# A change to a kernel

A Trainium2 kernel in raw Bass. Each change is traced through the code before it is run; then its result is given, and at the end why.

## The inputs

From the reference program:

~~~python
D_MODEL = 1024
BATCH = 1
SEQ = 256
DEPTH = 2
N_META = 16
D_RNN = D_MODEL
LRU_HEADS = 16
LRU_HEAD_DIM = D_RNN // LRU_HEADS
CONV_A = 4
LRU_C = 8.0
D_CONV = D_MODEL
CONV_B = 3
N_GROUPS = 4
EXPERTS_PER_GROUP = 8
N_EXPERTS = N_GROUPS * EXPERTS_PER_GROUP
TOP_K = 2
D_EXPERT = D_MODEL // 2
BLK = 128
N_MIXERS = 2
N_A_LAYERS = (DEPTH + 1) // 2
N_B_LAYERS = DEPTH // 2
ALPHA = (2.0 * DEPTH) ** 0.25
BETA = (8.0 * DEPTH) ** -0.25
LN_EPS = 1e-5
SSM_GROUP = 16
N_GROUPS_2 = D_MODEL // SSM_GROUP
SSM_STATE = 64
DT_MIN = 1e-3
DT_MAX = 1e-1
N_HEADS = 8
QK_NOPE = 128
QK_ROPE = 64
V_HEAD = 128
Q_LORA = 384
KV_LORA = 256
ROPE_THETA = 10000.0
Q_BLOCK = 128
SM_SCALE = (QK_NOPE + QK_ROPE) ** -0.5
NEG_INF = -1e30
D_FF = 4 * D_MODEL
N_A_LAYERS_2 = DEPTH // 2
N_B_LAYERS_2 = DEPTH - N_A_LAYERS_2
DN_ALPHA = (2 * DEPTH) ** 0.25
DN_BETA = (8 * DEPTH) ** -0.25
RMS_EPS = 1e-6
_drawn_inputs = setup_inputs
def setup_inputs(seed=0):
    out = dict(first_inputs(seed))
    for name, value in second_inputs(seed + 1).items():
        if name != "x":
            out[name + "_2"] = value
    return out
def setup_inputs(seed=0):
    import zlib
    import numpy as np
    out = dict(_drawn_inputs(seed))
    spreads = {}
    factors = {'lru_conv_b': 3.752,
     'lru_b_a': 8.0,
     'lru_b_i': 8.0,
     'moe_b_group': 8.0,
     'moe_b_expert': 7.02,
     'ssm_lam_re_2': 64.0,
     'ssm_lam_im_2': 45.768,
     'ssm_log_dt_2': 46.848,
     'ssm_b_re_2': 63.936,
     'ssm_b_im_2': 64.0,
     'ssm_c_re_2': 64.0,
     'ssm_c_im_2': 64.0,
     'kv_norm_g_2': 8.0,
     'q_norm_g_2': 8.0}
    for name, (base, spread) in spreads.items():
        noise = np.random.default_rng([zlib.crc32(name.encode()), seed]).standard_normal(out[name].shape)
        drawn = base * np.exp(spread * noise) if base else spread * noise
        out[name] = __import__('jax').numpy.asarray(drawn.astype(out[name].dtype))
    for name, factor in factors.items():
        out[name] = (out[name] * factor).astype(out[name].dtype)
    return out
~~~

## The kernel

This version passes the check below. Parts that the changes do not touch are left out, as marked.

~~~python
from contextlib import ExitStack
import math
import numpy as np
import concourse.bass as bass
from concourse import mybir
F32 = mybir.dt.float32
I32 = mybir.dt.int32
U32 = mybir.dt.uint32
ALU = mybir.AluOpType
ACT = mybir.ActivationFunctionType
AX = mybir.AxisListType
P = 128
D = 1024
DC = D // P
NMETA = 16
# ... lines 16 to 21 left out
NG, EPG = 4, 8
NE = NG * EPG
DE = D // 2
CAP = 32
ROUND_ROWS = NE * CAP
MAX_ROUNDS = -(-T // CAP)
# ... lines 28 to 34 left out
HEADS, NOPE, ROPE, VH = 8, 128, 64, 128
QL, KVL = 384, 256
SM_SCALE = (NOPE + ROPE) ** -0.5
# ... lines 38 to 45 left out
def first_and_second_block(nc, a, out):
    xs_dram = nc.dram_tensor("expert_rows_in", [MAX_ROUNDS * ROUND_ROWS, D], F32).ap()
    ys_dram = nc.dram_tensor("expert_rows_out", [MAX_ROUNDS * ROUND_ROWS, D], F32).ap()
    rot_dram = nc.dram_tensor("s5_rotations", [4, P, SLOT], F32).ap()
    ctx = ExitStack()
    with ctx:
        def sb(name, shape, dt=F32):
            return ctx.enter_context(nc.sbuf_tensor(name, shape, dt))
        ln_blocks = {"mix0": [0, 1, 2], "ffn0": [0, 1, 2], "mix1": [1, 2], "ffn1": [1, 2],
                     "s5": [1, 2], "mlp0": [1, 2], "mla": [1, 2], "mlp1": [1, 2]}
        ln_order = list(ln_blocks)
        shared, base = {}, {}
        def share(kind, counts):
            total = 0
            for name, n in counts:
                shared[name], base[name] = kind, total
                total += n
        for kind in ("var", "sd", "normed"):
            share(kind, [(f"{n}_{kind}", len(b)) for n, b in ln_blocks.items()])
        for kind in ("turned", "hT"):
            share(kind, [(f"x_{kind}", 6)] + [(f"{n}_{kind}", 2 * len(b)) for n, b in ln_blocks.items()])
        share("mixed", [(f"{n}_mixed", len(b)) for n, b in ln_blocks.items() if not n.startswith("ffn")])
        share("piece", [(f"{n}_piece", 7 if n.startswith("mlp") else 1) for n in ln_blocks if not n.startswith("ffn")])
# ... lines 69 to 79 stand in the diff
        share("dve_constants", [(n, 1) for n in ("par_ready", "lam", "soft", "p_half", "p_theta", "s5_coef", "s5_bb",
                                                 "maps_ready", "angles")])
        share("act_constants", [("lam_exp", 1), ("p_dt", 1), ("p_tanh", 1), ("p_sin", 4), ("s5_ncre", 1), ("a_tab", 3),
                                ("latent_rms", 2), ("ckvT", 1), ("cqT_a", 2), ("cqT", 1)])
        share("pe_constants", [("par_turned", 1), ("s5_coef_turned", 1), ("s5_bb_turned", 1), ("ckv_turned", 1),
                               ("cq_turned", 1), ("qr_turned", 2), ("kr_turned", 1)])
        share("evacuated", [("lru_evac", 16), ("sc_cg_out", 8), ("s5_g", 8), ("glu_sig", 8)])
        share("left_ready", [("lru_z", 8), ("sc_z", 8), ("s5_y", 8), ("glu_done", 8), ("oT", 8)])
        share("gated", [("lru_conv", 8), ("sc_gated", 8), ("s5_rotated", ST)])
        share("projected", [("lru_proj", 16), ("sc_cg", 8), ("glu_proj", 8)])
        share("projected_2", [("lru_gated", 8), ("sc_v", 8), ("s5_bu", ST), ("scores", 2 * HEADS)])
        share("projected_3", [("sc_bg", 8), ("s5_summed", ST), ("weighed", HEADS)])
        sems = {}
        def S(name):
            name = shared.get(name, name)
            if name not in sems:
                sems[name] = nc.alloc_semaphore(name)
            return sems[name]
        def nth(name, count):
            return S(name), base.get(name, 0) + count
# ... lines 100 to 104 left out
        rowb = sb("rowb", [P, D])
# ... lines 106 to 108 left out
        before = sb("before", [P, P])
        par = sb("par", [P, DC, 12])
        w_route = sb("w_route", [P, 2, DC, NG + NE])
        b_route = sb("b_route", [1, 2, NG + NE])
        iota_e = sb("iota_e", [P, NE])
# ... lines 114 to 119 left out
        gates = sb("gates", [P, 3, 2])
# ... lines 121 to 126 left out
        tmps = [tmp_a[:, :], multi[:, 2048:3072]]
        gain_bc, bias_bc = multi[:, 0:1024], multi[:, 1024:2048]
        xs_in = [multi[:, 256 * b:256 * b + 256] for b in range(2)]
        xT = [multi[:, 512 + 256 * b:768 + 256 * b].rearrange("p (k s) -> p k s", k=DC) for b in range(2)]
# ... lines 131 to 133 left out
        y_out = [multi[:, 1792 + 256 * b:2048 + 256 * b] for b in range(2)]
# ... lines 135 to 143 left out
        for i, (n, c0) in enumerate((("lru_x0", D), ("lru_x1", D + 512), ("lru_y0", 0), ("lru_y1", 512))):
            add(n, cols(lw, c0, 512), ("lru_proj", 4 * i + 4))
        def add_rows(prefix, w, pieces, stage, blocks):
            for j in range(pieces):
                over = (f"{stage}_mixed", blocks) if j == pieces - 1 else (f"{stage}_piece", j + 1)
# ... lines 149 to 164 left out
        def add_mlp(layer):
            for j in range(8):
                add(f"ff1_{layer}_{j}", cols(a["w_ff1_2"][layer], 512 * j, 512), (f"ff_proj{layer}", 4 * j + 4))
            add_rows(f"ff2_{layer}_", a["w_ff2_2"][layer], 8, f"mlp{layer}", 2)
        add_mlp(0)
        add("kv_a", cols(a["kv_w_a_2"], 0, KVL + ROPE), ("latent", 2))
# ... lines 171 to 181 left out
        for name, _, over in plan:
            if name.startswith("experts"):
# ... lines 184 to 193 left out
                turns = [t + NE // 2 for t in turns]
                for b in range(2):
                    for kind, s in order[b]:
                        holder[s] = (("down" if kind == "down" else "gate_up") + name[-1], NE - 1 + b)
# ... lines 198 to 203 left out
        def slot_wait(eng, name):
            eng.wait_ge(loaded[place[name]], 16 * (turn[name] + 1))
        def slot_view(name, k, n):
            return ring[:, place[name], 0:k * n].rearrange("p (k n) -> p k n", k=k)
        def region(start, *shape):
            n = 1
            for x in shape:
                n *= x
            v = work[:, start:start + n]
            if len(shape) == 2:
                return v.rearrange("p (a b) -> p a b", a=shape[0])
            if len(shape) == 3:
                return v.rearrange("p (a b c) -> p a b c", a=shape[0], b=shape[1])
            return v
# ... lines 218 to 228 left out
        sc_cv = [region(520 + 260 * b, TC) for b in range(2)]
        sc_a = region(1040, SEQ)
        sc_z = region(1300, DC, SEQ)
        early_rows = [region(1024 * i, 1024) for i in range(2)]
# ... lines 233 to 238 stand in the diff
        s5_t2 = region(10260, 1024)
        rot_k = region(10260, 4, SEQ)
        iota_t = region(11284, SEQ)
        s5_y = region(0, DC, SEQ)
# ... lines 243 to 248 left out
        s5_q1 = [t[:, 512 * b:512 * b + 512].rearrange("p (a n) -> p a n", a=2)
                 for t in (work[:, 9216:10240], rowb) for b in range(2)]
# ... lines 251 to 260 left out
        ckv = region(9472, 2, KVL + ROPE)
        cq = region(10112, 2, QL)
        ckvT = region(10880, KVL // P, SEQ)
        cqT = region(11392, QL // P, SEQ)
        cos_t = region(12160, 2, ROPE // 2)
        sin_t = region(12224, 2, ROPE // 2)
        ang = region(12288, 2, ROPE // 2)
        angk = region(12352, 2, ROPE // 2)
        qr_in = region(12416, HEADS, ROPE)
        qr_rot = region(12928, HEADS, ROPE)
        kr_rot = region(13440, 2, ROPE)
        prob = [region(13568 + 256 * b, SEQ) for b in range(2)] + [region(12416 + 256 * b, SEQ) for b in range(2)]
        probT = [region(14080 + 256 * b, 2, P) for b in range(2)]
        sq_sum = region(14592, 64)
        rope_u = region(14656, 512)
        pos_i = sb("pos_i", [P, 2], I32)
        pos_f = sb("pos_f", [P, 2])
        inv_f = region(15168, ROPE // 2)
        g_kv = region(15200, KVL)
        g_q = region(15456, QL)
        qr_rot_b = [qr_rot, qr_in]
        kr2 = region(15840, 2, 2, ROPE)
# ... lines 283 to 296 left out
        def _(sp):
            def slot_free(when):
                if when:
                    sp.wait_ge(*nth(when[0], when[1]))
            def load_experts(l, name):
                order, before_ = expert_at[name]
                w = {"gate": a["moe_w_gate"][l], "up": a["moe_w_up"][l], "down": a["moe_w_down"][l]}
                def load_pair(e, step, first):
                    for b in range(2):
                        for kind, s in order[b]:
                            src = w[kind][e + b]
                            if kind == "down":
                                src = src.rearrange("(q p) n -> p q n", p=P)
                                dst = ring[:, s, :].rearrange("p (q n) -> p q n", q=4)
                            else:
                                src = src.rearrange("(p k) n -> p (k n)", k=DC)
                                dst = ring[:, s, :]
                            if first:
                                slot_free(free_when[name][s])
                            else:
                                sp.wait_ge(*nth(("down" if kind == "down" else "gate_up") + str(l), step * 2 + (b - 1)))
                            sp.dma_start(dst, src).then_inc(loaded[s], 16)
                load_pair(0, 0, True)
                with sp.Fori(1, NE // 2) as step:
                    load_pair(step * 2, step, False)
                sp.wait_ge(*nth(f"rounds_known{l}", 1))
                rounds = sp.value_load(rounds_i[0:1, l:l + 1], min_val=1, max_val=MAX_ROUNDS)
                with sp.If(rounds > 1):
                    sp.wait_ge(*nth(f"down{l}", NE))
                    with sp.Fori(1, rounds) as r:
                        with sp.Fori(0, NE) as e:
                            n = (r - 1) * NE + e
                            sp.wait_ge(*nth(f"more_ready{l}", n + 1))
                            for kind, s in (("gate", 0), ("up", 1), ("down", 2)):
                                src = w[kind][e]
                                if kind == "down":
                                    src = src.rearrange("(q p) n -> p q n", p=P)
                                    dst = ring[:, s, :].rearrange("p (q n) -> p q n", q=4)
                                else:
                                    src = src.rearrange("(p k) n -> p (k n)", k=DC)
                                    dst = ring[:, s, :]
                                sp.dma_start(dst, src).then_inc(S(f"more_loaded{l}"), 16)
                        sp.wait_ge(*nth(f"more_used{l}", r * NE))
                        sp.sem_inc(S("more_rounds"), 1)
                sp.end_ifs()
            for b, (t0, n) in enumerate(BLOCKS):
                src = a["meta_tokens"] if b == 0 else a["x"][0, t0 - NMETA:t0 - NMETA + n, :]
                sp.dma_start(hres[0:n, b, :], src).then_inc(S(f"x_loaded{b}"), 16)
# ... lines 345 to 347 left out
            for src, n in vec:
                sp.dma_start(rowb[r:r + n, :], src).then_inc(S("vectors_loaded"), 16)
                r += n
            for i, w in enumerate((a["lru_w_a"][0], a["lru_w_i"][0])):
                for j in range(2):
                    sp.dma_start(w_gates[64 * j:64 * j + 64, i],
                                   w.rearrange("(m j) d e -> j d m e", j=2)[j]).then_inc(S("gates_loaded"), 16)
            names = [entry[0] for entry in plan]
            after_experts = {names[names.index(f"experts{l}") + 4]: l for l in range(2)}
            for name, src, _ in plan:
                if name in ("experts0", "experts1"):
# ... lines 359 to 365 stand in the diff
                    for b in range(2):
                        sp.wait_ge(*nth(f"rot_stored{b}", 16 * (int(name[-1]) + 1)))
                n = 1
                for x in src.shape[1:]:
                    n *= x
                dst = ring[:, s, 0:n]
                if len(src.shape) == 3:
                    dst = dst.rearrange("p (k n) -> p k n", k=src.shape[1])
                sp.dma_start(dst, src).then_inc(loaded[s], 16)
            for b in (1, 2):
                sp.wait_ge(*nth("mlp1_normed", b))
                t0 = BLOCKS[b][0] - NMETA
                sp.dma_start(out[0, t0:t0 + P, :], hres[:, b, :]).then_inc(S("stored"), 16)
            sp.wait_ge(*nth("stored", 32))
        @block.gpsimd
        def _(pool):
            step = [0]
            def link(ins):
                step[0] += 1
                ins.then_inc(S("pool_step"), 1)
                pool.wait_ge(*nth("pool_step", step[0]))
# ... lines 387 to 389 left out
            for l in range(2):
                pool.dma_start(w_route[:, l, :, 0:NG],
                               a["moe_w_group"][l].rearrange("(p k) n -> p k n", k=DC)).then_inc(S("route_loaded"), 16)
                pool.dma_start(w_route[:, l, :, NG:NG + NE],
                               a["moe_w_expert"][l].rearrange("(p k) n -> p k n", k=DC)).then_inc(S("route_loaded"), 16)
                pool.dma_start(b_route[0:1, l, 0:NG], a["moe_b_group"][l:l + 1, :]).then_inc(S("route_loaded"), 16)
                pool.dma_start(b_route[0:1, l, NG:NG + NE],
# ... lines 397 to 402 left out
            nc.gpsimd.iota(iota_e[:, :], pattern=[[1, NE]], base=0, channel_multiplier=0,
                           allow_small_or_imprecise_dtypes=True).then_inc(S("consts"), 1)
            nc.gpsimd.iota(marks[:, :], pattern=[[CAP, MAX_ROUNDS - 1]], base=CAP, channel_multiplier=0,
                           allow_small_or_imprecise_dtypes=True).then_inc(S("consts"), 1)
            nc.gpsimd.iota(int_p[:, 0:1], pattern=[[0, 1]], base=0, channel_multiplier=1).then_inc(S("consts"), 1)
            def broadcast_rows(n):
                g, b = ln_rows[n]
                i = ln_order.index(n)
                if i > 0:
                    prev = ln_order[i - 1]
                    pool.wait_ge(*nth(f"{prev}_normed", len(ln_blocks[prev])))
                rows_at = (gain_bc, bias_bc)
                if n.startswith("ffn"):
                    rows_at = early_rows
                else:
                    for dst, src in ((gain_bc, g), (bias_bc, b)):
                        pool.dma_start(dst[0:1, :], src).then_inc(S("rows_loaded"), 16)
                pool.wait_ge(*nth("rows_loaded", 32 * (i + 1)))
                for dst, src in zip((gain_bc, bias_bc), rows_at):
                    nc.gpsimd.partition_broadcast(dst, src[0:1, :], P).then_inc(S("rows_ready"), 1)
            def rows_of(dram, r0, n):
                return dram[bass.ds(r0, n), :]
            def load_s5():
                for i, src in enumerate((a["ssm_lam_re_2"][0], a["ssm_lam_im_2"][0])):
                    pool.dma_start(pre[0:SG, i, :], src).then_inc(S("s5_loaded"), 16)
                pool.dma_start(pre[0:SG, 2, 0:1], a["ssm_log_dt_2"][0].rearrange("(g o) -> g o", o=1)).then_inc(S("s5_loaded"), 16)
                for dst, src in ((s5_br, a["ssm_b_re_2"][0]), (s5_bi, a["ssm_b_im_2"][0])):
                    pool.dma_start(dst[0:SS, :].rearrange("p (g c) -> p g c", c=SC),
                                   src.rearrange("g p c -> p g c")).then_inc(S("s5_loaded"), 16)
                for i, src in enumerate((a["ssm_c_re_2"][0], a["ssm_c_im_2"][0])):
                    pool.dma_start(s5_c[:, i], src.rearrange("(m q) c p -> (q c) m p", q=8)).then_inc(S("s5_loaded"), 16)
                nc.gpsimd.iota(iota_t, pattern=[[1, SEQ]], base=0, channel_multiplier=0,
                               allow_small_or_imprecise_dtypes=True).then_inc(S("iota_t"), 1)
            def moe(l):
                blocks = ln_blocks[f"ffn{l}"]
                nb = len(blocks)
                def scatter(signal):
                    for i, b in enumerate(blocks):
                        n = BLOCKS[b][1]
                        for k in range(2):
                            pool.indirect_dma_start(
                                out=xs_dram, out_offset=bass.IndirectOffsetOnAxis(ap=slots_u[0:n, i, k:k + 1], axis=0),
# ... lines 445 to 448 left out
                scatter(f"scattered{l}")
                if l == 0:
                    load_s5()
                for dst, src in zip(early_rows, ln_rows[f"ffn{l}"]):
                    pool.dma_start(dst[0:1, :], src).then_inc(S("rows_loaded"), 16)
# ... lines 454 to 467 stand in the diff
                    pool.wait_ge(*nth(f"more_zero{l}", 1))
                    with pool.Fori(1, rounds) as r:
                        for c in range(ROUND_ROWS // P):
                            pool.dma_start(rows_of(xs_dram, r * ROUND_ROWS + c * P, P), rowb[:, :])\
                                .then_inc(S(f"more_zeroed{l}"), 16)
                        pool.wait_ge(*nth(f"more_zeroed{l}", r * (16 * (ROUND_ROWS // P))))
                    with pool.Fori(1, MAX_ROUNDS) as r:
                        for c in range(ROUND_ROWS // P):
                            pool.dma_start(rows_of(ys_dram, r * ROUND_ROWS + c * P, P), rowb[:, :])\
                                .then_inc(S(f"more_cleared{l}"), 16)
                        pool.wait_ge(*nth(f"more_cleared{l}", r * (16 * (ROUND_ROWS // P))))
                    scatter(f"more_scattered{l}")
                    pool.wait_ge(*nth(f"more_scattered{l}", 32 * nb))
                    with pool.Fori(1, rounds) as r:
                        with pool.Fori(0, NE) as e:
                            n = (r - 1) * NE + e
                            row0 = r * ROUND_ROWS + e * CAP
                            for q in range(1):
                                pool.dma_start(xs_in[0], rows_of(xs_dram, row0, CAP).rearrange("s (q c) -> (s q) c", q=4))\
                                    .then_inc(S(f"more_xs{l}"), 16)
# ... lines 488 to 515 stand in the diff
            for c in range(ROUND_ROWS // P):
                pool.dma_start(xs_dram[P * c:P * c + P, :], rowb[:, :]).then_inc(S("rows_zeroed"), 16)
            moe(0)
            broadcast_rows("mix1")
            for g in range(8):
# ... lines 521 to 524 left out
            broadcast_rows("s5")
# ... lines 526 to 545 left out
            broadcast_rows("mlp0")
            broadcast_rows("mla")
# ... lines 548 to 551 left out
            for dst, src, n in ((inv_f, a["inv_freq"], ROPE // 2), (g_kv, a["kv_norm_g_2"], KVL), (g_q, a["q_norm_g_2"][0], QL)):
                pool.dma_start(dst[0:1, :], src.rearrange("(o n) -> o n", o=1)).then_inc(S("attn_rows"), 16)
            pool.wait_ge(*nth("attn_rows", 48))
            for dst in (inv_f, g_kv, g_q):
                nc.gpsimd.partition_broadcast(dst, dst[0:1, :], P).then_inc(S("attn_bc"), 1)
            broadcast_rows("mlp1")
        @block.tensor
        def _(pe):
            def transposes(n, blocks, hold, src=None, width=4):
                for i, b in enumerate(blocks):
                    m = BLOCKS[b][1]
                    pe.wait_ge(*nth(hold, i + 1)) if hold else pe.wait_ge(*nth(f"x_loaded{b}", 16))
                    for h in range(2):
                        j = 2 * i + h
                        if j >= 2:
                            pe.wait_ge(*nth(f"{n}_hT", j - 1))
                        for c in range(4):
                            mm = pe.transpose(ps[:, j % 2, c * P:c * P + m], hres[0:m, b, (4 * h + c) * P:(4 * h + c + 1) * P],
                                              ident[0:m, 0:m])
                        mm.then_inc(S(f"{n}_turned"), 1)
            def project(name, c, bank, t0, n, sem_):
                w = slot_view(name, DC, 512)
                for k in range(DC):
                    mm = pe.matmul(ps[:, bank, 0:n], w[:, k, P * c:P * c + P], hT[:, k, t0:t0 + n],
                                   start=(k == 0), stop=(k == DC - 1))
                mm.then_inc(S(sem_), 1)
            def rows_out(n, blocks, pieces, left, t_off):
# ... lines 579 to 589 left out
                for p_ in range(last - 1):
                    slot_wait(pe, pieces[p_])
                    for b in blocks:
                        mm = piece(p_, b)
                    mm.then_inc(S(f"{n}_piece"), 1)
                for b in blocks:
                    slot_wait(pe, pieces[last - 1])
                    mm = piece(last - 1, b)
                    if b == blocks[-1]:
                        mm.then_inc(S(f"{n}_piece"), 1)
                    slot_wait(pe, pieces[last])
                    piece(last, b).then_inc(S(f"{n}_mixed"), 1)
            def gate_up(eng, x, b, bank, g):
                gu = ring[:, g:g + 2, :].rearrange("p u (k n) -> p k u n", k=DC)
                for k in range(DC):
                    for q in range(4):
                        mm = pe.matmul(ps[32 * q:32 * q + 32, bank, 0:256].rearrange("p (u n) -> p u n", u=2),
                                       x[:, k, :], gu[:, k, :, P * q:P * q + P], start=(k == 0), stop=(k == DC - 1))
                return mm
            def down(hT_, bank, s):
                w = ring[:, s, :].rearrange("p (k n) -> p k n", k=4)
                for k in range(4):
                    for q in range(4):
                        mm = pe.matmul(ps[32 * q:32 * q + 32, bank, 0:256], hT_[:, 32 * k:32 * k + 32],
                                       w[:, k, 256 * q:256 * q + 256], start=(k == 0), stop=(k == 3))
                return mm
            def s5_constants(k):
# ... lines 617 to 621 left out
                if k == 5:
                    pe.wait_ge(*nth("s5_bb", 1))
                    for i, src in enumerate((s5_t0, s5_t1)):
                        for h in range(2):
                            for c in range(4):
                                mm = pe.transpose(ps[:, (0, 1, 6, 7)[2 * i + h], 256 + SS * c:256 + SS * c + SS],
                                                  src[0:SS, P * (4 * h + c):P * (4 * h + c + 1)], ident[0:SS, 0:SS])
# ... lines 629 to 635 left out
            def moe(l):
                blocks = ln_blocks[f"ffn{l}"]
                transposes(f"mix{l}", blocks, f"mix{l}_normed")
                pe.wait_ge(*nth(f"mix{l}_hT", 2 * len(blocks)))
# ... lines 640 to 642 left out
                for i, b in enumerate(blocks):
# ... lines 644 to 647 left out
                    mm = pe.matmul(ps[:, 7, 36 * i:36 * i + 36], ones[0:1, :], b_route[0:1, l, :],
                                   start=False, stop=(i == len(blocks) - 1), skip_group_check=True)
                mm.then_inc(S(f"logits{l}"), 1)
                pe.wait_ge(*nth(f"choice{l}", 1))
                nb = len(blocks)
                o = rowb[:, 800:800 + 32 * nb].rearrange("p (b e) -> p b e", b=nb)
# ... lines 654 to 661 left out
                order, turns0 = expert_at[f"experts{l}"]
                def expert(n, st, b, first=False):
                    o_ = dict(order[b])
                    g, d_ = o_["gate"], o_["down"]
                    pe.wait_ge(*nth(f"xs_loaded{l}_{b}", (st + 1) * 16))
                    for h in range(2):
                        mm = pe.transpose(ps[:, b, P * h:P * h + P], xs_in[b][:, P * h:P * h + P], ident[:, :])
                    mm.then_inc(S(f"xs_turned{l}"), 1)
                    pe.wait_ge(*nth(f"xT_ready{l}", n + 1))
                    pe.wait_ge(loaded[g], (st + (turns0[g] + 1)) * 16)
                    pe.wait_ge(loaded[g + 1], (st + (turns0[g + 1] + 1)) * 16)
                    mm = gate_up(pe, xT[b], b, 2 + b, g)
                    mm.then_inc(S(f"gate_up{l}"), 1)
                    pe.wait_ge(*nth(f"hid_ready{l}", n + 1))
                    pe.transpose(ps[:, 6 + b, 0:P], hid[b], ident[:, :]).then_inc(S(f"hid_turned{l}"), 1)
                    pe.wait_ge(*nth(f"hidT_ready{l}", n + 1))
                    pe.wait_ge(loaded[d_], (st + (turns0[d_] + 1)) * 16)
                    if not first:
                        pe.wait_ge(*nth(f"y_ready{l}", n - 1))
# ... lines 681 to 689 left out
                with pe.Fori(PREP_STEPS if l == 0 else 1, NE // 2) as i:
# ... lines 691 to 693 left out
                with pe.If(rounds > 1):
                    pe.wait_ge(*nth(f"y_ready{l}", NE))
                    with pe.Fori(1, rounds) as r:
                        with pe.Fori(0, NE) as e:
                            n = (r - 1) * NE + e
                            pe.wait_ge(*nth(f"more_xs{l}", (n + 1) * 16))
                            for h in range(2):
                                mm = pe.transpose(ps[:, 0, P * h:P * h + P], xs_in[0][:, P * h:P * h + P], ident[:, :])
                            mm.then_inc(S(f"more_turned{l}"), 1)
                            pe.wait_ge(*nth(f"more_xT{l}", n + 1))
                            pe.wait_ge(*nth(f"more_loaded{l}", (n + 1) * 48))
                            gate_up(pe, xT[0], 0, 2, 0).then_inc(S(f"more_gate_up{l}"), 1)
                            pe.wait_ge(*nth(f"more_hid{l}", n + 1))
                            pe.transpose(ps[:, 6, 0:P], hid[0], ident[:, :]).then_inc(S(f"more_hid_turned{l}"), 1)
                            pe.wait_ge(*nth(f"more_hidT{l}", n + 1))
                            down(hidT[0], 4, 2).then_inc(S(f"more_used{l}"), 1)
                pe.end_ifs()
            pe.wait_ge(*nth("ident", 1))
            transposes("x", [0, 1, 2], None)
            pe.wait_ge(*nth("vectors_loaded", 16 * 7))
            for c in range(DC):
                mm = pe.transpose(ps[:, 7, 12 * c:12 * c + 12], rowb[0:12, P * c:P * c + P], ident[0:12, 0:12])
# ... lines 716 to 747 left out
            for m in range(DC):
                for i, kind in enumerate(("cg", "v", "bg")):
                    j = 3 * m + i
                    name = f"sc_{kind}{m // 4}"
# ... lines 752 to 755 left out
                    bank = 2 + 3 * (m % 2) + i
                    t0, n = (t_first, TC) if kind != "bg" else (NMETA, SEQ)
                    project(name, m % 4, bank, t0, n, f"sc_{kind}")
# ... lines 759 to 801 left out
            for m in range(DC):
                for i, kind in enumerate("vg"):
                    name = f"glu_{kind}{m // 4}"
# ... lines 805 to 815 left out
            def mlp(layer, before_):
                transposes(before_, [1, 2], f"{before_}_normed")
                pe.wait_ge(*nth(f"{before_}_hT", 4))
                for c in range(DFF // P):
                    name = f"ff1_{layer}_{c // 4}"
                    if c % 4 == 0:
                        slot_wait(pe, name)
                    if c >= 4:
                        pe.wait_ge(*nth(f"ff_relu{layer}", c - 3))
                    project(name, c % 4, 2 + c % 4, NMETA, SEQ, f"ff_proj{layer}")
                pe.wait_ge(*nth(f"ff_sq{layer}", DFF // P))
                rows_out(f"mlp{layer}", [1, 2], [f"ff2_{layer}_{j}" for j in range(8)], ff, NMETA)
# ... lines 828 to 830 left out
            for name, n, bank in (("kv_a", KVL + ROPE, 2), ("q_a", QL, 4)):
                slot_wait(pe, name)
                w = slot_view(name, DC, n)
                for b in range(2):
                    for k in range(DC):
                        mm = pe.matmul(ps[:, bank + b, 0:n], hT[:, k, NMETA + P * b:NMETA + P * b + P], w[:, k, :],
# ... lines 837 to 860 left out
            for b in range(2):
                for hh in range(2):
                    bank = (7, 0, 1, 6)[2 * b + hh]
                    for k in range(2):
                        mm = pe.matmul(ps[:, bank, :].rearrange("p (h n) -> p h n", h=4), ckvT[:, k, P * b:P * b + P],
# ... lines 866 to 879 left out
            for b in range(2):
                bank = (7, 0)[b]
                pe.wait_ge(*nth("values_out", b + 1))
                for hh in range(2):
                    w = slot_view(f"q_b{hh}", 3, 768).rearrange("p k (h n) -> p k h n", h=4)
                    for k in range(3):
                        mm = pe.matmul(ps[:, bank, 256 * hh:256 * hh + 256].rearrange("p (h n) -> p h n", h=4),
                                       cqT[:, k, P * b:P * b + P], w[:, k, :, NOPE:NOPE + ROPE],
# ... lines 888 to 940 left out
        def _(act):
            A = nc.scalar.activation
            step = [0]
            def link(ins):
                step[0] += 1
                ins.then_inc(S("act_step"), 1)
                act.wait_ge(*nth("act_step", step[0]))
# ... lines 948 to 972 left out
            def moe(l):
                blocks = ln_blocks[f"ffn{l}"]
# ... lines 975 to 982 left out
                act.wait_ge(*nth(f"scattered{l}", 32 * nb))
                act.wait_ge(*nth(f"mix{l}_normed", nb))
                def load_rows(row0, b):
                    act.dma_start(xs_in[b], xs_dram[bass.ds(row0, CAP), :].rearrange("s (q c) -> (s q) c", q=4))\
                        .then_inc(S(f"xs_loaded{l}_{b}"), 16)
                def expert(n, b):
                    act.wait_ge(*nth(f"gate_up{l}", n + 1))
# ... lines 990 to 1007 left out
                with act.If(rounds > 1):
                    with act.Fori(1, rounds) as r:
                        with act.Fori(0, NE) as e:
                            n = (r - 1) * NE + e
                            act.wait_ge(*nth(f"more_gate_up{l}", n + 1))
# ... lines 1013 to 1074 left out
            def mlp(layer, before_):
                deviations(before_)
                evac_turned(before_, [1, 2])
                for c in range(DFF // P):
                    act.wait_ge(*nth(f"ff_proj{layer}", c + 1))
                    A(ff[:, c, :], ps[:, 2 + c % 4, 0:SEQ], ACT.Relu).then_inc(S(f"ff_relu{layer}"), 1)
# ... lines 1081 to 1088 left out
            for i, (bank, n, full, dst) in enumerate(((2, KVL, KVL + ROPE, ckv), (4, QL, QL, cq))):
                for b in range(2):
                    act.wait_ge(*nth("latent", 2 * i + b + 1))
                    A(dst[:, b, :], ps[:, bank + b, 0:full], ACT.Copy).then_inc(S("latent_out"), 1)
# ... lines 1093 to 1133 left out
        def _(dve):
            V = nc.vector
            step = [0]
            def link(ins):
                step[0] += 1
                ins.then_inc(S("dve_step"), 1)
                dve.wait_ge(*nth("dve_step", step[0]))
# ... lines 1141 to 1146 left out
            def normalised(n, i, b, write):
                m = BLOCKS[b][1]
                x = tmps[i % 2][0:m, :]
                if i == 0:
                    dve.wait_ge(*nth("rows_ready", 2 * (ln_order.index(n) + 1)))
# ... lines 1152 to 1156 left out
                src, dst, bias = write(x, hres[0:m, b, :], bias_bc[0:m, :])
                V.scalar_tensor_tensor(out=dst, in0=src, scalar=mean_var[0:m, i, 3:4], in1=bias, op0=ALU.mult, op1=ALU.add)\
                    .then_inc(S(f"{n}_normed"), 1)
            def plain(x, dst, bias):
                return x, dst, bias
            def to_packed(x, dst, bias):
                return packed(x), two(dst, P), packed(bias)
            def mix_norm(n, write=plain):
                blocks = ln_blocks[n]
                for i, b in enumerate(blocks):
                    m = BLOCKS[b][1]
                    dve.wait_ge(*nth(f"{n}_mixed", i + 1))
                    link(V.scalar_tensor_tensor(out=tmps[i % 2][0:m, :], in0=hres[0:m, b, :], scalar=ALPHA,
# ... lines 1170 to 1173 left out
            def route(l):
                nb = len(ln_blocks[f"ffn{l}"])
                rt, rb = tmp_a[:, :], rowb[:, :]
# ... lines 1177 to 1185 left out
                em, ind = v3(rb, 0, NE), v3(rb, 96, NE)
                o1, o2 = v3(rb, 192, NE), v3(rb, 288, NE)
                both = v3(rb, 800, NE)
                rank, cmp8 = v3(rb, 384, NE), v3(rb, 480, MAX_ROUNDS - 1)
# ... lines 1190 to 1194 left out
                def first_index(values, top, w, scratch, dst):
                    link(V.tensor_tensor(scratch, values, wide(top, w), ALU.is_lt))
                    link(V.scalar_tensor_tensor(out=scratch, in0=scratch, scalar=BIG, in1=iot(w), op0=ALU.mult, op1=ALU.add))
                    link(V.tensor_reduce(dst, scratch, AX.X, ALU.min))
# ... lines 1199 to 1202 left out
                V.tensor_copy(em, lo[:, :, NG:NG + NE])
# ... lines 1204 to 1210 left out
                for j in range(nb):
                    V.tensor_tensor(em4[:, j], em4[:, j], pen[:, j].unsqueeze(2).to_broadcast([P, NG, EPG]), ALU.add)\
                        .then_inc(S(f"masked{l}"), 1)
                dve.wait_ge(*nth(f"masked{l}", nb))
                for v, ix, o, last in ((v1, i1, o1, False), (v2, i2, o2, True)):
                    link(V.tensor_reduce(v, em, AX.X, ALU.max))
                    first_index(em, v, NE, ind, ix)
                    link(V.tensor_tensor(o, iot(NE), wide(ix, NE), ALU.is_equal))
# ... lines 1219 to 1232 left out
                V.tensor_copy(gates[:, 0:nb, 0], p1)
                link(V.tensor_tensor(gates[:, 0:nb, 1], p1, vexp, ALU.mult))
                dve.wait_ge(*nth(f"ranks{l}", 1))
                link(V.tensor_copy(rank, ps[:, 6, 0:32 * nb].rearrange("p (b e) -> p b e", b=nb)))
                for k, (o, ix, rk) in enumerate(((o1, i1, rk1), (o2, i2, rk2))):
# ... lines 1238 to 1242 left out
                    link(V.scalar_tensor_tensor(out=rk, in0=p2, scalar=float(ROUND_ROWS - CAP), in1=rk, op0=ALU.mult, op1=ALU.add))
                    link(V.scalar_tensor_tensor(out=rk, in0=ix, scalar=float(CAP), in1=rk, op0=ALU.mult, op1=ALU.add))
# ... lines 1245 to 1323 left out
            def prep_maps(k):
                if k == 0:
                    dve.wait_ge(*nth("s5_bb_turned", 1))
                    for i in range(2):
                        for h in range(2):
                            src = ps[:, (0, 1, 6, 7)[2 * i + h], 256:512].rearrange("p (c n) -> p c n", c=4)
                            for eo in range(2):
                                V.tensor_scalar(maps[:, i, 4 * h:4 * h + 4, SS * eo:SS * eo + SS], src, even_odd[:, eo:eo + 1], None,
# ... lines 1332 to 1357 left out
            def moe(l):
                blocks = ln_blocks[f"ffn{l}"]
                mix_norm(f"mix{l}", to_packed)
                route(l)
                def expert(n, b, pre_, xb, gb, yb):
                    dve.wait_ge(*nth(f"{pre_[0]}{l}", n + 1))
                    V.tensor_copy(xT[b].rearrange("p (q h) s -> p h q s", h=2),
                                  ps[:, xb, 0:256].rearrange("p (h s q) -> p h q s", h=2, q=4)).then_inc(S(f"{pre_[1]}{l}"), 1)
                    dve.wait_ge(*nth(f"{pre_[2]}{l}", n + 1))
                    V.tensor_tensor(hid[b], silu[b], ps[:, gb, P:2 * P], ALU.mult).then_inc(S(f"{pre_[3]}{l}"), 1)
                names_ = ("xs_turned", "xT_ready", "silu", "hid_ready")
                def pair(i, first, beside=None):
                    for b in range(2):
                        n = i * 2 + b
# ... lines 1372 to 1378 stand in the diff
                pair(0, True)
                if l == 0:
                    for st in range(1, PREP_STEPS):
                        pair(st, False, s5_constants)
                with dve.Fori(PREP_STEPS if l == 0 else 1, NE // 2) as i:
                    pair(i, False)
                rounds = dve.value_load(rounds_i[0:1, l:l + 1], min_val=1, max_val=MAX_ROUNDS)
                with dve.If(rounds > 1):
                    with dve.Fori(1, rounds) as r:
                        with dve.Fori(0, NE) as e:
                            n = (r - 1) * NE + e
                            expert(n, 0, ("more_turned", "more_xT", "more_silu", "more_hid"), 0, 2, 4)
                            dve.wait_ge(*nth(f"more_used{l}", n + 1))
                            V.tensor_copy(y_out[0], ps[:, 4, 0:256]).then_inc(S(f"more_y{l}"), 1)
                dve.end_ifs()
                nb = len(blocks)
                for i, b in enumerate(blocks):
# ... lines 1396 to 1405 stand in the diff
                    if i >= 1:
                        normalised(f"ffn{l}", i - 1, blocks[i - 1], plain)
                normalised(f"ffn{l}", nb - 1, blocks[nb - 1], plain)
            V.memset(eps_t[:, 0:1], LN_EPS)
# ... lines 1410 to 1539 left out
            def mlp(layer):
                for c in range(DFF // P):
                    dve.wait_ge(*nth(f"ff_relu{layer}", c + 1))
                    V.tensor_tensor(ff[:, c, :], ff[:, c, :], ff[:, c, :], ALU.mult).then_inc(S(f"ff_sq{layer}"), 1)
                mix_norm(f"mlp{layer}")
# ... lines 1545 to 1555 left out
            def rotate(x, dst, nh, b):
                h = ROPE // 2
# ... lines 1558 to 1561 left out
                link(V.tensor_tensor(u[1], x[:, :, h:ROPE], s, ALU.mult))
                link(V.tensor_tensor(dst[:, :, 0:h], u[0], u[1], ALU.subtract))
                V.tensor_tensor(u[0], x[:, :, 0:h], s, ALU.mult)
                link(V.tensor_tensor(u[1], x[:, :, h:ROPE], c, ALU.mult))
                return V.tensor_tensor(dst[:, :, h:ROPE], u[0], u[1], ALU.add)
# ... lines 1567 to 1569 left out
            for i, (x, n, g, sem_) in enumerate(((ckv, KVL, g_kv, "kv_normed"), (cq, QL, g_q, "q_normed"))):
                for b in range(2):
                    V.scalar_tensor_tensor(out=x[:, b, 0:n], in0=x[:, b, 0:n], scalar=sq_sum[:, 8 + 2 * i + b:9 + 2 * i + b],
                                           in1=g, op0=ALU.mult, op1=ALU.mult).then_inc(S(sem_), 1)
            dve.wait_ge(*nth("a_tab", 3))
            for b in range(2):
                link(rotate(ckv[:, b:b + 1, KVL:KVL + ROPE], kr2[:, b, 0:1, :], 1, b))
# ... lines 1577 to 1581 left out
            for b in range(2):
                dve.wait_ge(*nth("q_rope", b + 1))
                src = ps[:, (7, 0)[b], :].rearrange("p (h n) -> p h n", h=HEADS)
                rotate(src, qr_rot_b[b], HEADS, b).then_inc(S("q_rotated"), 1)
# ... lines 1586 to 1619 left out
def kernel(**inputs):
# ... lines 1621 to 1626 left out
    for name, value in inputs.items():
        v = _np.ascontiguousarray(value)
        arrays[f"in_{name}"] = v
        args[name] = nc.dram_tensor(f"in_{name}", v.shape, _mybir.dt.from_np(v.dtype), kind="ExternalInput").ap()
# ... lines 1631 to 1637 left out
~~~

## The check

Each version is built for the chip and then run in the instruction-level simulator with its race detector on. The run must end, and the outputs must be finite and agree with the reference within bounds. A version can fail by a data race, a semaphore race, a deadlock, NaN or inf, wrong values, a read of memory that it has not written, or a refusal by the build. The simulator fills memory that was never written with NaN and refuses most reads of bytes that still belong to an earlier tile.

## Change 1, to the kernel above

~~~diff
--- before.py
+++ after.py
@@ -69,11 +69,11 @@
         for kind in ("gate_up", "silu", "hid_ready", "hid_turned", "hidT_ready", "down", "y_ready", "xs_turned", "xT_ready"):
             share(kind, [(f"{kind}{l}", NE) for l in range(2)])
         for b in range(2):
-            share(f"y_stored_{b}", [(f"y_stored{l}_{b}", 64 * (NE // 2)) for l in range(2)])
+            share(f"y_stored_{b}", [(f"y_stored{l}_{b}", 16 * (NE // 2)) for l in range(2)])
             share(f"xs_loaded_{b}", [(f"xs_loaded{l}_{b}", 16 * (NE // 2)) for l in range(2)])
         for kind in ("logits", "choice", "ranks", "glog", "gexp", "vdiff", "vexp", "slots_ready", "rounds_known"):
             share(kind, [(f"{kind}{l}", 1) for l in range(2)])
-        for kind, each in (("masked", 1), ("scattered", 32), ("gathered", 32), ("rowb_free", 1)):
+        for kind, each in (("masked", 1), ("scattered", 32), ("gathered", 32)):
             share(kind, [(f"{kind}{l}", each * (3 - l)) for l in range(2)])
         for kind in ("ff_proj", "ff_relu", "ff_sq"):
             share(kind, [(f"{kind}{l}", DFF // P) for l in range(2)])
@@ -233,6 +233,7 @@
         pre = work[:, 3348:3348 + 24 * 64].rearrange("p (a b) -> p a b", a=24)
         s5_br, s5_bi, s5_t0, s5_t1 = (region(4884 + 1024 * i, 1024) for i in range(4))
         s5_c = region(8980, 2, DC, SS)
+        expert_rows = [[region(4884 + 1024 * (2 * i + k), 1024) for k in range(2)] for i in range(3)]
         maps = region(8192 + 4096, 4, DC, P)
         rot = [region(4884 + 2048 * b, 4, 2, SEQ) for b in range(2)]
         s5_cm = [region(10004, P), region(10132, P)]
@@ -359,7 +360,7 @@
                     load_experts(int(name[-1]), name)
                     continue
                 if name in after_experts:
-                    sp.wait_ge(*nth(f"gathered{after_experts[name]}", 64))
+                    sp.wait_ge(*nth(f"gathered{after_experts[name]}", 32 * (3 - after_experts[name])))
                 s = place[name]
                 slot_free(free_when[name])
                 if name.startswith("s5_rot"):
@@ -454,14 +455,13 @@
                 def store(n, b, row0, sem_, ready):
                     pool.wait_ge(*nth(ready, n))
                     pool.sem_inc(S("pool_seen"), 1)
-                    for q in range(4):
-                        pool.dma_start(ys_dram[bass.ds(row0, CAP), 256 * q:256 * q + 256],
-                                       y_out[b][32 * q:32 * q + 32, :]).then_inc(S(sem_), 16)
+                    pool.dma_start(ys_dram[bass.ds(row0, CAP), :].rearrange("s (q c) -> q s c", q=4), y_out[b])\
+                        .then_inc(S(sem_), 16)
                 with pool.Fori(0, NE // 2) as i:
                     for b in range(2):
                         store(i * 2 + (b + 1), b, i * (2 * CAP) + CAP * b, f"y_stored{l}_{b}", f"y_ready{l}")
                 for b in range(2):
-                    pool.wait_ge(*nth(f"y_stored{l}_{b}", 64 * (NE // 2)))
+                    pool.wait_ge(*nth(f"y_stored{l}_{b}", 16 * (NE // 2)))
                 rounds = pool.value_load(rounds_i[0:1, l:l + 1], min_val=1, max_val=MAX_ROUNDS)
                 with pool.If(rounds > 1):
                     nc.gpsimd.memset(rowb[:, :], 0.0).then_inc(S(f"more_zero{l}"), 1)
@@ -488,28 +488,23 @@
                             pool.wait_ge(*nth(f"more_xs{l}", (n + 1) * 16))
                             nc.gpsimd.sem_inc(S(f"more_ready{l}"), 1)
                             store(n + 1, 0, row0, f"more_stored{l}", f"more_y{l}")
-                            pool.wait_ge(*nth(f"more_stored{l}", (n + 1) * 64))
+                            pool.wait_ge(*nth(f"more_stored{l}", (n + 1) * 16))
                 pool.end_ifs()
                 def gather(table):
                     for i, b in enumerate(blocks):
                         n = BLOCKS[b][1]
-                        if i >= 2:
-                            pool.wait_ge(*nth(f"ffn{l}_normed", i - 1))
-                        if i >= 1:
-                            pool.wait_ge(*nth(f"rowb_free{l}", i))
-                        for k, dst in enumerate((tmps[i % 2], rowb[:, :])):
+                        for k in range(2):
                             pool.indirect_dma_start(
-                                out=dst[0:n, :], out_offset=None, in_=table,
+                                out=expert_rows[i][k][0:n, :], out_offset=None, in_=table,
                                 in_offset=bass.IndirectOffsetOnAxis(ap=slots_u[0:n, i, k:k + 1], axis=0))\
                                 .then_inc(S(f"gathered{l}"), 16)
-                        if i == 0:
-                            broadcast_rows(f"ffn{l}")
                 with pool.If(rounds < 2):
                     gather(ys_dram[0:ROUND_ROWS, :])
                 pool.end_ifs()
                 with pool.If(rounds > 1):
                     gather(ys_dram)
                 pool.end_ifs()
+                broadcast_rows(f"ffn{l}")
             broadcast_rows("mix0")
             pool.wait_ge(*nth("par_ready", 1))
             link(nc.gpsimd.memset(rowb[:, :], 0.0))
@@ -1372,7 +1367,7 @@
                         expert(n, b, names_, b, 2 + b, 4 + b)
                         dve.wait_ge(*nth(f"down{l}", n + 1))
                         if not first:
-                            dve.wait_ge(*nth(f"y_stored{l}_{b}", i * 64))
+                            dve.wait_ge(*nth(f"y_stored{l}_{b}", i * 16))
                         V.tensor_copy(y_out[b], ps[:, 4 + b, 0:256]).then_inc(S(f"y_ready{l}"), 1)
                         if beside:
                             beside(n)
@@ -1396,10 +1391,9 @@
                     m = BLOCKS[b][1]
                     x = tmps[i % 2][0:m, :]
                     dve.wait_ge(*nth(f"gathered{l}", 32 * (i + 1)))
-                    link(V.tensor_scalar(x, x, gates[0:m, i, 0:1], None, ALU.mult))
-                    V.scalar_tensor_tensor(out=x, in0=rowb[0:m, :], scalar=gates[0:m, i, 1:2], in1=x, op0=ALU.mult, op1=ALU.add)\
-                        .then_inc(S(f"rowb_free{l}"), 1)
-                    dve.wait_ge(*nth(f"rowb_free{l}", i + 1))
+                    y1, y2 = (t[0:m, :] for t in expert_rows[i])
+                    link(V.tensor_scalar(x, y1, gates[0:m, i, 0:1], None, ALU.mult))
+                    link(V.scalar_tensor_tensor(out=x, in0=y2, scalar=gates[0:m, i, 1:2], in1=x, op0=ALU.mult, op1=ALU.add))
                     link(V.scalar_tensor_tensor(out=two(x, DC), in0=unpacked(hres[0:m, b, :]), scalar=ALPHA, in1=two(x, DC),
                                                 op0=ALU.mult, op1=ALU.add))
                     statistics(f"ffn{l}", i, b)
~~~

### Trace

1. Hunks in order.
   - Semaphore bases: `y_stored` goes from 64 to 16 per store, and `rowb_free` is dropped.
   - `expert_rows`: six new views of `work`, at columns 4884 + 1024·(2i+k).
   - SP: the wait before the fourth load after each experts entry goes from 64 to 32·(3−l).
   - Pool `store`: four DMAs become one 3-D DMA. The final wait becomes 16·16.
   - Pool `more_stored`: the wait goes from 64 to 16 per expert.
   - Pool `gather`: targets become `expert_rows[i][k]`. The waits on `ffn{l}_normed` and `rowb_free` go, and `broadcast_rows` moves after both If blocks.
   - DVE `pair`: `i * 64` becomes `i * 16`.
   - DVE combine: reads `y1, y2` from `expert_rows[i]`, writes `x` in `tmps`, and `rowb_free` goes.

2. `y_stored` counts. NE is 32, so each b gets 16 stores of 16 = 256 per layer. The base for l=1 is 16·16 = 256.
   - DVE pair 1 waits for 16 (store 0). Pair 8 waits for 128 (stores 0 to 7). Pair 15 waits for 240.
   - At each wait only store i−1 can be in flight on that semaphore, because store i needs the `y_ready` that follows the wait.
   - Pool ends at 256, the full total. These counts close.

3. `more_stored` counts. `store` now adds 16, and the next line waits for `(n + 1) * 16` before the next expert. One DMA is outstanding at a time, so this closes too.

4. Store shapes. `y_out[b]` is [128, 256], with partition 32q+s holding columns 256q onward of row s. The destination `"s (q c) -> q s c"` is [4, 32, 256] and walks q, then s, then c. Element order agrees: partition 33 is q=1, s=1 on both sides. Both hold 32768 elements. The source has two dims and the destination three. No printed line shows whether the builder asks for equal rank, so this remains a small doubt about the build.

5. Space. `expert_rows` spans 4884 to 4884+6144 = 11028, inside `work`, since `maps` begins at 12288.
   - Block 0 takes 4884..6932, block 1 takes 6932..8980, block 2 takes 8980..11028.
   - These cover `s5_br`, `s5_bi`, `s5_t0`, `s5_t1` (4884..8980), `s5_c` (8980..10004), `s5_cm` (10004..10260) and part of `s5_t2`/`rot_k`. `iota_t` at 11284 and `pre` at 3348..4884 are clear.

6. Does the layer 0 gather destroy S5 constants still needed? The DVE runs `pair(st, False, s5_constants)` for early pairs, with later pairs behind it. Pool's gather follows `y_stored` at 256, which needs the last `y_ready`, behind that DVE work. PE and ACT work feeding those pairs is behind the same chain. `s5_bb_turned` is awaited in `prep_maps(0)`. The steps that consume `s5_c` are left out, so that part is not settled by printed lines.

7. Does the layer 1 gather meet `rot` (4884..8980)? Its blocks 0 and 1 are exactly that range. SP waits on `rot_stored{b}` before loading `s5_rot`. The rotation stores themselves, and any Pool wait on them, are in left-out lines, so nothing is claimed.

8. `broadcast_rows(f"ffn{l}")` now runs after all gathers. It writes `gain_bc, bias_bc`, columns 0..2048 of `multi`, holding `xs_in`, `xT` and `y_out[0]`. The expert reads ended before the last `y_ready`, and the store reads before `y_stored` at 256. With more rounds, each store is awaited. DVE `normalised` waits `rows_ready`, and Pool needs nothing further from the DVE to issue it, so there is no cycle.

9. `tmps`. `x` is now only written by the DVE. `tmps[1]` is columns 2048..3072, overlapping `y_out[1]` at 2048..2304. The DVE writes it after a `gathered` wait, and every gather is issued after the stores have landed. For i=2, `tmps[0]` is reused after `normalised(..., 0, ...)`, which runs at i=1 on the same engine. `link` orders the reads and writes of `x`.

10. `gathered` in the old code. Two DMAs for block 0 raise it to 32. Before block 1, Pool had `wait_ge(rowb_free, 1)`, signalled by the DVE after its wait for 32. So when the DVE waited for 32, only block 0's two DMAs could add to the semaphore. For block 1, only its two could take it from 32 to 64.

11. `gathered` in the new code, l=0. The loop body holds only `pool.indirect_dma_start(...).then_inc(S(f"gathered{l}"), 16)`. Pool issues six DMAs back to back: (0,0), (0,1), (1,0), (1,1), (2,0), (2,1), 96 in all. Can the DVE's `dve.wait_ge(*nth(f"gathered{l}", 32 * (i + 1)))` at i=0, value 32, be met by increments other than block 0's?
    - The Trainium skill's DMA page says a transfer's engines each post their own +1 when their share lands, and that two DMAs in flight sharing one semaphore let a wait pass before the earlier has landed. It also says DMAs on one queue are not ordered in completion.
    - A reachable mix: (0,0) gives 16, (0,1) gives 10 and (1,0) gives 6, which makes 32 with part of (0,1) missing.
    - The DVE then reads `y2 = expert_rows[0][1]`.

12. Does another line close it? Between the gathers and `y1, y2` there is only that wait. `rows_ready` is not awaited until `normalised`, later than the first combine. At i=1 the value 64 can be made up partly from block 2. At i=2 the value 96 is the full total and is sound. For l=1, i=0 has the same fault (32 of 64), while i=1 is the total. The removed `rowb_free` wait carried this ordering, besides protecting the buffer.

13. SP's new wait is the full total, 96 for l=0 and 64 for l=1, so it is sound and stricter than before.

14. Weighing. The DVE's partial waits on `gathered` with up to six DMAs in flight are faulty on every build of this code, since the order of increments is never enforced. The unread overlap in steps 6 and 7 and the rank doubt in step 4 are only possible. The race detector should object to the wait that several DMAs' increments can meet, at layer 0's first combine. The forecast is a semaphore race.

Verdict before the run: it fails with a semaphore race (chance of passing: 17 in 100).

### Result

The version failed with a semaphore race.

~~~text
SemaphoreRace: DVE (I-6466) waits for semaphore $121 gathered >= 32, which can be met by Pool (I-709) (incremented it to 16), Pool (I-712) (incremented it to 32) and also by Pool (I-721) (incremented it to 80), Pool (I-724) (incremented it to 96): on hardware the wait may pass after either.
~~~

## Trying a fix

Steps 11 and 12 found this. DVE I-6466 is the layer 0 wait for `gathered >= 32`; Pool I-709 and I-712 bring the counts 16 and 32, while I-721 and I-724, counted to 80 and 96, may supply them instead. Waiting for `32 * nb` leaves no substitute.

~~~diff
--- before.py
+++ after.py
@@ -1391,5 +1391,5 @@
                     m = BLOCKS[b][1]
                     x = tmps[i % 2][0:m, :]
-                    dve.wait_ge(*nth(f"gathered{l}", 32 * (i + 1)))
+                    dve.wait_ge(*nth(f"gathered{l}", 32 * nb))
                     y1, y2 = (t[0:m, :] for t in expert_rows[i])
                     link(V.tensor_scalar(x, y1, gates[0:m, i, 0:1], None, ALU.mult))
~~~

The DVE now waits for 96 in layer 0 and 64 above its base in layer 1, each the full total, so all rows have landed. Layer 1 increments come behind layer 0's DVE waits. The gathers stay back to back in separate buffers. No count, space or semaphore is added, and Pool needs nothing from this DVE work. The remaining risk is a hidden overlap of `expert_rows` with `s5_c` or `rot`, whose uses are partly left out. Chance of passing: 77 in 100.

The patched version failed with a data race.

~~~text
RaceCondition: Single-core race (core 0)
WRITE(tmp_a) without proper synchronization with prior op READ(tmp_a) which is DVE instruction #423, but this WRITE is only synchronized with DVE instructions through #422.
Prior Instruction I-6494 : DVE TensorScalarPtr wait:S[dve_step]>=194 out=[dt.float32@hres_set:[[3072, 16], [1, 1024]]] in=[dt.float32@tmp_a_set:[[1024, 16], [1, 1024]], dt.float32@mean_var_set+3:[[12, 16], [1, 1]], dt.float32@multi_set+1024:[[3072, 16], [1, 1024]]] op0=AluOpType.mult reverse0=False op1=AluOpType.add reverse1=False apply_transpose=False is_tensor_scalar_addr=False is_scalar_tensor_tensor=True is_tensor_tensor_scan=False negate_second_output=False  update:S[normed]++1
[cut]
~~~

### A second try, on top of the first

The first fault is gone: the run passed the `gathered` wait, and a fault it had hidden now shows. I-6494 is DVE instruction #423, block 0's last step in `normalised("ffn0", 0, ...)`: it reads 16 partitions of `tmp_a` and increments `normed`. The cut message does not print the write. By the code it is block 2's `V.tensor_scalar(x, y1, ...)`: `tmps[2 % 2]` is `tmp_a`, and no wait lies between, so the DVE is ordered only through #422. Before the change, Pool waited for `ffn{l}_normed` at `i - 1` before gathering into that tile, and the DVE waited for that gather. The change dropped the wait though `tmps` still alternates over two tiles. The wait must return on the DVE, now the writer; layer 1 has two blocks and reuses none.

~~~diff
--- before.py
+++ after.py
@@ -1392,4 +1392,6 @@
                     x = tmps[i % 2][0:m, :]
                     dve.wait_ge(*nth(f"gathered{l}", 32 * nb))
+                    if i >= 2:
+                        dve.wait_ge(*nth(f"ffn{l}_normed", i - 1))
                     y1, y2 = (t[0:m, :] for t in expert_rows[i])
                     link(V.tensor_scalar(x, y1, gates[0:m, i, 0:1], None, ALU.mult))
~~~

At i=2 the DVE waits for the first `ffn0_normed`, which its own `normalised` call for block 0 issued during i=1, so the wait can be met and the read of `tmp_a` ends before the write. Block 1's increment comes after this wait and cannot stand in for it. The patch touches no base or count. What remains is whether left-out S5 lines still use the columns under `expert_rows`; the detector has raised nothing there so far. Chance of passing: 82 in 100.

The patched version passed the check.

The patch cures both faults, but orders more than needed: the first combine of each layer waits for all of its gathers, six in layer 0 and four in layer 1, giving up its overlap with the later ones. A semaphore for each block would let it wait for its own two. Separate rows and back-to-back gathers stay. The pass, not run on a chip, shows no clash over `expert_rows`, which rested on left-out lines. The first try's "Pool needs nothing from this DVE work" is too broad: `broadcast_rows("mix1")` waits for `ffn0_normed`. The second try's "no wait lies between" is not exact either: the `gathered` wait lies between, but it does not cover the read of `tmp_a`.

## Why change 1 failed

The Trainium skill's DMA page gives the rule: DMA completions are not ordered and each engine posts its own +1, so while several DMAs that share a semaphore are in flight, a count short of their total does not tell whose data has landed. Pool's `rowb_free` waits kept the next block's DMAs from being issued before the DVE had passed its wait; without them the DVE on a chip could read rows that have not landed.

The second rule is that a compute instruction may overwrite a tile that it does not itself read only when the tile's last read is known to have finished. The check asks for a wait or an explicit drain between two instructions of the DVE too: the detector counted the read as unfinished until a wait ordered the DVE behind it. The run does not show whether a chip would overwrite the tile before that read had ended.

The trace in hindsight. The forecast was right, for the right cause; steps 10 to 12 decided it. Step 11's mix used block 1's increments, while the message names block 2's; 16 + 10 + 6 = 32 still holds.

Step 9 is false in "`link` orders the reads and writes of `x`": the last read of `tmps[0]` in `normalised` carries only `.then_inc(S(f"{n}_normed"), 1)`, and no wait for that signal stood before the write at `i=2`. The patched version adds it. Step 13's "stricter than before" holds for layer 0 only (64 to 96); layer 1 stays 64.

Steps 6 and 7 rested on left-out lines. The patched version keeps the columns of `expert_rows` and passed, so the check found no clash there. It also keeps the 3-D store; the build had accepted it already in the failing version, which answers step 4's rank doubt.

To carry over. When a change removes a wait between groups of DMAs that share a semaphore, check for every wait on it that each increment it does not count is ordered after the wait or after the increments it does count. Where that fails, wait for the full total or give each group its own semaphore. Then find what else the removed waits ordered, here the reuse of `tmps[0]`.
